# A change to a kernel

A Trainium2 kernel in raw Bass. Each change is traced through the code before it is run; then its result is given, and at the end why.

## The inputs

From the reference program:

~~~python
D_MODEL = 1024
BATCH = 1
SEQ = 512
DEPTH = 2
DEC_BATCH = 8
DEC_SEQ = 16
PAST_LEN = 128
CHUNK = 64
Q_BLOCK = 128
N_EVEN = (DEPTH + 1) // 2
N_ODD = DEPTH // 2
D_FF = ((8 * D_MODEL // 3 + 127) // 128) * 128
EPS = 1e-6
NEG_INF = -1e30
LRU_W = D_MODEL // 2
LRU_BLOCKS = 8
LRU_BLOCK = LRU_W // LRU_BLOCKS
LRU_C = 8.0
CONV_W = 4
FOX_HEADS = 8
FOX_DH = (D_MODEL // 2) // FOX_HEADS
FOX_W = FOX_HEADS * FOX_DH
EVEN_MIX_W = LRU_W + FOX_W
EVEN_PROJ = 2 * LRU_W + 3 * FOX_W + FOX_HEADS
DIFF_HEADS = 8
DIFF_DH = D_MODEL // (2 * DIFF_HEADS)
DIFF_W = DIFF_HEADS * 2 * DIFF_DH
ROT_DIM = DIFF_DH // 4
ROPE_THETA = 500000.0
kernel_name = 'streaming_hybrid_rglru_fox_diffattn_step'
_drawn_inputs = setup_inputs
def setup_inputs(seed: int = 0) -> dict:
    key = jax.random.key(seed)
    ks = jax.random.split(key, 24)
    nrm = jax.random.normal
    f32 = jnp.float32
    u = jax.random.uniform(ks[18], (N_EVEN, LRU_W), f32, 0.9, 0.999)
    s = u ** (1.0 / LRU_C)
    return {
        'x_prompt': nrm(ks[0], (BATCH, SEQ, D_MODEL), f32),
        'x_sample': nrm(ks[1], (DEC_BATCH, DEC_SEQ, D_MODEL), f32),
        'cache_fox_k': nrm(ks[2], (N_EVEN, DEC_BATCH, PAST_LEN, FOX_HEADS, FOX_DH), f32),
        'cache_fox_v': nrm(ks[3], (N_EVEN, DEC_BATCH, PAST_LEN, FOX_HEADS, FOX_DH), f32),
        'cache_fox_logf': jax.nn.log_sigmoid(2.0 + 0.5 * nrm(ks[4], (N_EVEN, DEC_BATCH, PAST_LEN, FOX_HEADS), f32)),
        'state_lru_h': 0.5 * nrm(ks[5], (N_EVEN, DEC_BATCH, LRU_W), f32),
        'state_lru_conv': nrm(ks[6], (N_EVEN, DEC_BATCH, CONV_W - 1, LRU_W), f32),
        'cache_diff_k': nrm(ks[7], (N_ODD, DEC_BATCH, PAST_LEN, DIFF_HEADS, 2 * DIFF_DH), f32),
        'cache_diff_v': nrm(ks[8], (N_ODD, DEC_BATCH, PAST_LEN, DIFF_HEADS, 2 * DIFF_DH), f32),
        'norm_g': 1.0 + 0.05 * nrm(ks[9], (DEPTH, 6, D_MODEL), f32),
        'w_ffn_in': nrm(ks[10], (DEPTH, 2, D_MODEL, 2 * D_FF), f32) * D_MODEL ** -0.5,
        'w_ffn_out': nrm(ks[11], (DEPTH, 2, D_FF, D_MODEL), f32) * D_FF ** -0.5,
        'w_in_even': nrm(ks[12], (N_EVEN, D_MODEL, EVEN_PROJ), f32) * D_MODEL ** -0.5,
        'b_fox_f': 2.0 + 0.5 * nrm(ks[13], (N_EVEN, FOX_HEADS), f32),
        'lru_conv_w': nrm(ks[14], (N_EVEN, CONV_W, LRU_W), f32) * CONV_W ** -0.5,
        'lru_conv_b': 0.01 * nrm(ks[15], (N_EVEN, LRU_W), f32),
        'lru_w_gates': nrm(ks[16], (N_EVEN, LRU_BLOCKS, LRU_BLOCK, 2 * LRU_BLOCK), f32) * LRU_BLOCK ** -0.5,
        'lru_b_gates': 0.01 * nrm(ks[17], (N_EVEN, LRU_BLOCKS, 2 * LRU_BLOCK), f32),
        'lru_lambda': jnp.log(s) - jnp.log1p(-s),
        'w_out_even': nrm(ks[19], (N_EVEN, EVEN_MIX_W, D_MODEL), f32) * EVEN_MIX_W ** -0.5,
        'w_in_odd': nrm(ks[20], (N_ODD, D_MODEL, 3 * DIFF_W), f32) * D_MODEL ** -0.5,
        'diff_lambda': 0.1 * nrm(ks[21], (N_ODD, 4, DIFF_DH), f32),
        'diff_subln_g': 1.0 + 0.05 * nrm(ks[22], (N_ODD, 2 * DIFF_DH), f32),
        'w_out_odd': nrm(ks[23], (N_ODD, DIFF_W, D_MODEL), f32) * DIFF_W ** -0.5,
    }
def setup_inputs(seed=0):
    import zlib
    import numpy as np
    out = dict(_drawn_inputs(seed))
    spreads = {}
    factors = {'lru_b_gates': 8.0}
    for name, (base, spread) in spreads.items():
        noise = np.random.default_rng([zlib.crc32(name.encode()), seed]).standard_normal(out[name].shape)
        drawn = base * np.exp(spread * noise) if base else spread * noise
        out[name] = jnp.asarray(drawn.astype(out[name].dtype))
    for name, factor in factors.items():
        out[name] = (out[name] * factor).astype(out[name].dtype)
    return out
~~~

## The kernel

This version passes the check below. Parts that the changes do not touch are left out, as marked.

~~~python
from contextlib import ExitStack
import concourse.bass as bass
from concourse import mybir
F32 = mybir.dt.float32
F32R = mybir.dt.float32r
ACT = mybir.ActivationFunctionType
ALU = mybir.AluOpType
AX = mybir.AxisListType
P = 128
EPS = 1e-6
D = 1024
KD = D // P
SEQ = 512
NS, TS = 8, 16
PAST = 128
TOK = SEQ + NS * TS
NT = TOK // P
# ... lines 18 to 24 stand in the diff
DH = 64
CW = 4
UP = CW - 1 + SEQ
US = CW - 1 + TS
# ... lines 29 to 32 left out
BW = 512
SLOT = BW + TOK
C_ID, C_UT, C_ONE, C_SL, C_NT, C_NC, C_UB = (i * P for i in (0, 1, 2, 5, 6, 7, 8))
# ... lines 36 to 38 left out
C_ALL = C_NS + TS
R_BUF, R_H0, R_CW, R_CB, R_LAM, R_BR, R_BI = 0, 24, 32, 36, 37, 38, 39
R_ALL = 40
UNITS = {}
# ... lines 43 to 46 left out
    UNITS[_name] = _at
    _at += _n
RESULT = [(UNITS[_n], KD if _n[1] == "O" else KF) for _n in ("B0", "EO", "B1", "B2", "OO", "B3")]
CHUNKS = {"A0": 0, "EG": KF, "A1": KF + CL, "A2": 2 * KF + CL, "A3": 3 * KF + CL}
XT = {"pre0": 0, "pre1": 5, "yE": 10, "pre2": 15, "pre3": 20, "pre4": 25, "yO": 30, "pre5": 35}
# ... lines 52 to 55 left out
def build_trunk(nc, a, o):
    ctx = ExitStack()
    with ctx:
        def sb(name, shape, dt=F32):
            return ctx.enter_context(nc.sbuf_tensor(name, shape, dt))
        def sem(name):
            return ctx.enter_context(nc.semaphore(name))
        x = sb("x", [P, NT, D])
        tok = sb("tok", [P, NT, D])
        xT_hi = sb("xT_hi", [P, KD, TOK], F32R)
        xT_lo = sb("xT_lo", [P, KD, TOK], F32R)
        raw = sb("raw", [P, 4, D])
        w_hi = sb("w_hi", [P, 2, SLOT], F32R)
        w_lo = sb("w_lo", [P, 2, SLOT], F32R)
        gain = sb("gain", [P, 2, D])
        arena = sb("arena", [P, 3 * NT * D])
        att = sb("att", [P, 3456])
        scratch = sb("scratch", [P, D])
        con = sb("con", [P, C_ALL])
        par = sb("par", [P, CL, R_ALL])
        small = sb("small", [P, 512])
        ps = ctx.enter_context(nc.psum_tensor("ps", [P, 8, 512], F32))
        psf = ps[:, :, :].rearrange("p b n -> p (b n)")
# ... lines 79 to 97 left out
        bfb = small[:, 136:144]
        lsz, lst1, lst2, lst3 = (small[:, 144 + 44 * i:188 + 44 * i] for i in range(4))
# ... lines 100 to 107 left out
        lo_done = sem("lo_done")
        used = sem("used")
        a_mm = sem("a_mm")
        silu_done = sem("silu_done")
        h_done = sem("h_done")
        m_mm = sem("m_mm")
        m_out = sem("m_out")
# ... lines 115 to 120 left out
        xt_ps = sem("xt_ps")
        xt_hi, xt_lo = sem("xt_hi"), sem("xt_lo")
        vs, ss_, gs = sem("vector_step"), sem("scalar_step"), sem("pool_step")
        t_mm, t_out = sem("t_mm"), sem("t_out")
# ... lines 125 to 131 stand in the diff
        e_abs, e_exp = sem("e_abs"), sem("e_exp")
        cq_mm, cq_done = sem("cq_mm"), sem("cq_done")
        conv_done, gate_mm = sem("conv_done"), sem("gate_mm")
        r_done, i_done, a_done, t_done = sem("r_done"), sem("i_done"), sem("a_done"), sem("t_done")
# ... lines 136 to 152 left out
        pt_mm, pt_done, pv_mm, o_done = sem("pt_mm"), sem("pt_done"), sem("pv_mm"), sem("o_done")
# ... lines 154 to 156 left out
        gate = view(arena, CL * UW, CL, TOK)
        at = CL * UW + CL * TOK
        vE = view(arena, at, NT, LW)
        qTE = view(arena, at + NT * LW, CL, TOK)
        kTE = view(arena, at + 2 * NT * LW, CL, TOK)
        at += 3 * NT * LW
        w_gate = view(arena, at, CL, 2, P)
# ... lines 164 to 171 stand in the diff
        hl_rows = view(arena, at + 488, LW)
        prow = view(att, 0, LW)
        wf_raw = view(att, LW, KD, NH)
        lam_in = view(att, 576, 4, DH)
# ... lines 176 to 181 stand in the diff
        kTO = view(arena, 2 * NT * D, KD, TOK)
        rot = [view(att, 640 * i, NT, 2 * NH, 8) for i in range(4)]
        sub_g = gain[:, 0, 0:P]
        negc = view(scratch, 0, 2, 512)
        stE = view(att, 0, 3, 512)
        ptE = view(att, 2048, 2, 4, P)
        pO = view(att, 0, 3, 2, 512)
        ptO = gain[:, 1, :].rearrange("p (a b c) -> p a b c", a=2, b=4)
        kts = [view(att, 1152 * i, KD, PAST + TS) for i in range(2)]
# ... lines 191 to 196 left out
        def bank(b, n=512, at=0):
            return ps[:, b, at:at + n]
        def out_bank(n, t):
            return (5 * n + t) % 8
        def sp_unit(sp, u, it, src):
            if it is not None or u >= 4:
                sp.wait_ge(lo_done, (u - 3) + 4 * it if it is not None else u - 3)
            dst = raw[:, u % 4, 0:src.shape[-1]] if len(src.shape) == 2 else \
                raw[:, u % 4, :].rearrange("p (k n) -> p k n", n=P)
            sp.dma_start(dst, src).then_inc(raw_in[u % 4], 16)
        def sp_pairs(sp, name, w, stride, pairs):
            u0 = UNITS[name]
# ... lines 209 to 236 left out
        def sp_caches(sp, odd):
            w = (1 + odd) * 512
            kc, vc = (a["cache_diff_k"], a["cache_diff_v"]) if odd else (a["cache_fox_k"], a["cache_fox_v"])
            for s in range(NS):
                if s == 0:
                    sp.wait_ge(lo_done, UNITS["OO"] if odd else UNITS["EO"])
# ... lines 243 to 250 left out
        def _(sp):
# ... lines 252 to 266 left out
            for t in range(NT):
                sp.wait_ge(x_done, 5 * 5 + t + 1)
                dst = o["y_prompt"][0, t * P:(t + 1) * P, :] if t < NP else \
                    o["y_sample"].rearrange("s t d -> (s t) d")
                sp.dma_start(dst, x[:, t, :]).then_inc(out_sem, 16)
            sp.wait_ge(out_sem, 16 * NT)
        def act_hi(act, u, it, n):
            act.wait_ge(raw_in[u % 4], 16 * (u // 4 + 1) + (0 if it is None else 16 * it))
            if it is not None or u >= 2:
                act.wait_ge(used, u - 1 if it is None else (u - 1) + 4 * it)
            return nc.scalar.activation(w_hi[:, u % 2, 0:n], raw[:, u % 4, 0:n], ACT.Copy)
        def dve_lo(dve, u, it, n):
            dve.wait_ge(hi_done, u + 1 if it is None else (u + 1) + 4 * it)
# ... lines 280 to 284 left out
        def act_hi_b(act, u, it, k):
            act_hi(act, u, it, BW)
            nc.scalar.activation(w_hi[:, u % 2, BW:SLOT], at_chunk(k, it), ACT.Copy).then_inc(hi_done, 1)
        def dve_lo_b(dve, u, it, k):
            dve_lo(dve, u, it, BW)
            nc.vector.tensor_tensor(w_lo[:, u % 2, BW:SLOT], at_chunk(k, it),
                                    w_hi[:, u % 2, BW:SLOT].bitcast(F32), ALU.subtract).then_inc(lo_done, 1)
        def reg(base, it, per):
            return base if it is None else base + it * per
        def half_ready(eng, u0, c0, c, it, which, half):
            if half == 0:
                eng.wait_ge(a_mm, reg(2 * (c0 + c) + which + 1, it, 4))
            else:
                eng.wait_ge(used, reg(u0 + 2 * c + which + 1, it, 4))
        FFN_A = ["A0", "A1", "A2", "A3"]
        def act_ffn(act, f, tail):
            u0, c0, b0 = UNITS["A%d" % f], CHUNKS["A%d" % f], UNITS["B%d" % f]
            def gate_half(c, it, half):
                w = HALVES[half][1]
                half_ready(act, u0, c0, c, it, 0, half)
                if it is not None or c0 + c > 0:
                    act.wait_ge(h_done, reg(2 * (c0 + c - 1) + half + 1, it, 4))
                nc.scalar.activation(silu[:, half, 0:w], bank(4 * (c % 2) + half, w), ACT.Silu).then_inc(silu_done, 1)
            def chunk(c, it):
                act_hi(act, u0 + 2 * c + 2, it, D).then_inc(hi_done, 1)
                gate_half(c, it, 0)
                gate_half(c, it, 1)
                act_hi(act, u0 + 2 * c + 3, it, D).then_inc(hi_done, 1)
# ... lines 313 to 322 left out
            act.wait_ge(h_done, 2 * (c0 + KF))
# ... lines 324 to 337 left out
        def dve_ffn(dve, f):
            u0, c0, b0 = UNITS["A%d" % f], CHUNKS["A%d" % f], UNITS["B%d" % f]
            def hidden_half(c, it, half):
                at0, w = HALVES[half]
                half_ready(dve, u0, c0, c, it, 1, half)
                dve.wait_ge(silu_done, reg(2 * (f * KF + c) + half + 1, it, 4))
                dst = hid[:, c, at0:at0 + w] if it is None else \
                    hid[:, bass.ds(it * 2 + c, 1), at0:at0 + w].rearrange("p a n -> p (a n)")
                nc.vector.tensor_tensor(dst, silu[:, half, 0:w], bank(4 * (c % 2) + 2 + half, w),
                                        ALU.mult).then_inc(h_done, 1)
            def chunk(c, it):
                dve_lo(dve, u0 + 2 * c + 2, it, D).then_inc(lo_done, 1)
                hidden_half(c, it, 0)
                hidden_half(c, it, 1)
                dve_lo(dve, u0 + 2 * c + 3, it, D).then_inc(lo_done, 1)
# ... lines 353 to 362 left out
            dve.wait_ge(h_done, 2 * (c0 + KF))
            for k in range(1, 4):
                dve_lo_b(dve, b0 + k, None, k)
            with dve.Fori(1, KF // 4, 1) as it:
                for k in range(4):
                    dve_lo_b(dve, b0 + k, it, k)
            for k in range(4 * (KF // 4), KF):
                dve_lo_b(dve, b0 + k, None, k)
            for k in range(2):
                dve_lo_b(dve, b0 + KF + k, None, k)
# ... lines 373 to 400 stand in the diff
                chunk(1, it)
        def pe_row_unit(pe, u, it, k, lhs, banks, start, stop, before=None, done=None):
            pe.wait_ge(lo_done, reg(u + 1, it, 2))
            wh, wl = w_hi[:, u % 2, 0:BW], w_lo[:, u % 2, 0:BW]
            for t in range(NT):
                if before:
                    before(t)
                xh, xl = lhs(u, k, t)
                dst = bank(banks[t])
                nc.tensor.matmul(dst, xl, wh, start=start, stop=False)
                nc.tensor.matmul(dst, xh, wl, start=False, stop=False)
                mm = nc.tensor.matmul(dst, xh, wh, start=False, stop=stop)
# ... lines 413 to 418 stand in the diff
        def xt_lhs(u, k, t):
            return xT_hi[:, k, t * P:(t + 1) * P], xT_lo[:, k, t * P:(t + 1) * P]
        def pe_ffn_out(pe, f, p):
            b0, c_end = UNITS["B%d" % f], CHUNKS["A%d" % f] + KF
            for n in range(2):
                banks = [out_bank(n, t) for t in range(NT)]
                u = b0 + n * KF
                def free(t):
                    if n == 0 and t in (0, 4):
                        pe.wait_ge(h_done, 2 * c_end - (2 if t == 0 else 0))
                    if n == 1 and banks[t] < 5:
                        pe.wait_ge(m_out, 10 * p + banks[t] + 1)
                pe_row_unit(pe, u, None, 0, slot_lhs, banks, True, False, before=free)
                pe_row_unit(pe, u + 1, None, 1, slot_lhs, banks, False, False)
# ... lines 433 to 440 stand in the diff
                    act.wait_ge(m_mm, 4 * (2 * p + n) + t + 1)
                else:
                    act.wait_ge(used, RESULT[p][0] + RESULT[p][1] * (n + 1))
                nc.scalar.activation(tok[:, t, n * BW:(n + 1) * BW], bank(out_bank(n, t)), ACT.Copy).then_inc(m_out, 1)
        last_square = []
        def act_norm(act, p, nxt=None):
            def square_after(done, count):
# ... lines 448 to 450 left out
            def sq_m(t):
                act_result(act, p, 1, [t])
                act.wait_ge(m_out, 10 * p + 5 + t + 1)
# ... lines 454 to 475 left out
        def pool_norm(pool, p):
            def inv(t, src, dst, ready, count, done):
                pool.wait_ge(ready, count)
                nc.gpsimd.tensor_scalar(vtmp[:, t:t + 1], src[:, t:t + 1], 1.0 / D, EPS, ALU.mult, ALU.add).then_inc(gs, 1)
                pool_count[0] += 1
                pool.wait_ge(gs, pool_count[0])
                nc.gpsimd.tensor_tensor(dst[:, t:t + 1], vtmp[:, t:t + 1], nhalf, ALU.pow).then_inc(done, 1)
# ... lines 483 to 487 left out
        def dve_norm(dve, p, nxt=None):
            def post(t):
# ... lines 490 to 494 left out
                nc.vector.scalar_tensor_tensor(x[:, t, :], tok[:, t, :], STEP[p], x[:, t, :],
                                               ALU.mult, ALU.add).then_inc(x_done, 1)
            def pre(t):
# ... lines 498 to 502 left out
            for t in range(NT + 2):
                if t < NT and p >= 0:
                    post(t)
                if p < 5:
                    if 1 <= t <= NT:
                        pre(t - 1)
                    if t >= 2:
                        dve_xt(dve, "pre%d" % (p + 1), t - 2, t - 2)
# ... lines 511 to 518 stand in the diff
                pe.wait_ge(tok_ready, READY[name] + j + 1)
# ... lines 520 to 538 stand in the diff
                pool.wait_ge(x_done, 5 * p)
            if p == 4:
                pool.wait_ge(tok_ready, READY["yO"] + NT)
            pool.dma_start(gain[:, 0, :], a["norm_g"][GAIN_POST[p][0], GAIN_POST[p][1]].partition_broadcast(P))\
                .then_inc(gpost_in, 16)
        def pool_gain_pre(pool, p):
            if p:
                pool.wait_ge(tok_ready, READY["pre%d" % (p - 1)] + NT)
# ... lines 547 to 551 left out
        def link(dve, ins):
            vcount[0] += 1
            ins.then_inc(vs, 1)
            dve.wait_ge(vs, vcount[0])
# ... lines 556 to 559 left out
        def pe_blocks(pe, name, first, blocks, t0, start=None, between=None):
            def one(b, it):
                def free(t):
                    if start and it is None and b == 0:
                        start(t)
                    elif t0 or b or it is not None:
                        pe.wait_ge(t_out, reg(t0 + 5 * (b - 1) + t + 1, it, 5))
                for k in range(KD):
                    u = UNITS[name] + (first + b) * KD + k
                    pe.wait_ge(lo_done, reg(u + 1, it, KD))
                    wh, wl = w_hi[:, u % 2, 0:BW], w_lo[:, u % 2, 0:BW]
                    for t in range(NT):
                        if k == 0:
                            free(t)
                        xh, xl = xt_lhs(u, k, t)
# ... lines 575 to 579 left out
                    mm.then_inc(used, 1)
# ... lines 581 to 589 left out
        def act_blocks(act, name, dests, t0, scales, before):
            for b in range(len(dests)):
                for k in range(2, KD + (2 if b + 1 < len(dests) else 0)):
                    act_hi(act, UNITS[name] + b * KD + k, None, BW).then_inc(hi_done, 1)
                before(b)
                act_block_out(act, name, b, dests[b], t0, scales[b])
        def act_block_out(act, name, b, dest, t0, scale):
            for t in range(NT):
                if t < NT - 1:
                    act.wait_ge(t_mm, 4 * (t0 // 5 + b) + t + 1)
                else:
                    act.wait_ge(used, UNITS[name] + (b + 1) * KD)
                nc.scalar.activation(dest(t), bank(t), ACT.Copy, scale=scale).then_inc(t_out, 1)
        def dve_units(dve, u0, count):
            with dve.Fori(0, count // 4, 1) as it:
                for j in range(4):
                    dve_lo(dve, u0 + j, it, BW).then_inc(lo_done, 1)
            for j in range(4 * (count // 4), count):
                dve_lo(dve, u0 + j, None, BW).then_inc(lo_done, 1)
# ... lines 609 to 614 left out
        def dve_tr(dve, i, dst):
            dve.wait_ge(tr_mm, i + 1)
            nc.vector.tensor_copy(dst, bank(5 + i % 2).rearrange("p (c n) -> p c n", n=P)).then_inc(tr_out, 1)
        def pe_mix_out(pe, name, p, y):
            for n in range(2):
                banks = [out_bank(n, t) for t in range(NT)]
                def free(t):
                    if n == 0 and t == 0:
                        pe.wait_ge(xt_lo, XT[y] + NT)
                        if y == "yE":
# ... lines 625 to 634 stand in the diff
                act_hi(act, u0 + i, None, BW).then_inc(hi_done, 1)
            act_result(act, p, 0)
            for i in range(KD + 2, 2 * KD):
                act_hi(act, u0 + i, None, BW).then_inc(hi_done, 1)
# ... lines 639 to 703 left out
        def act_sample(act, odd):
            kT, v, n = kv(odd)
            sp_, sat = s_sp[odd], s_sat[odd]
            for s in range(NS + 1):
                g = NS * odd + s
                if s < NS:
# ... lines 710 to 714 left out
                    nc.scalar.activation(kts[s % 2][:, 0:n, 0:PAST], psf[:, 0:n * P].rearrange("p (c t) -> p c t", t=PAST),
                                         ACT.Copy).then_inc(kt_done, 1)
# ... lines 717 to 723 left out
                if s:
# ... lines 725 to 728 left out
                    nc.scalar.activation(sat, bank(7, 2 * P).rearrange("p (j n) -> p j n", j=2),
                                         ACT.Copy).then_inc(sat_done, 1)
        def dve_sample(dve, odd):
# ... lines 732 to 770 left out
            def normalize(s):
# ... lines 772 to 778 left out
                if odd:
# ... lines 780 to 783 left out
                    nc.vector.scalar_tensor_tensor(mine, sp_[:, 0, P:P + TS], rinv[:, 0, j:j + 1], sp_[:, 1, P:P + TS],
                                                   ALU.mult, ALU.add).then_inc(sa_done, 1)
# ... lines 786 to 812 left out
            dst = tok[:, NP, :] if odd else tok[:, NP, LW:D]
# ... lines 814 to 818 left out
        NSTEP = NP * NH
        def sc_bank(n, odd):
            return 2 * (n % 2) if odd else (0, 1, 7)[n % 3]
        def pe_prompt(pe, odd):
            st = steps(odd)
            g0 = NSTEP * odd
            for j in range(NSTEP + 3):
# ... lines 826 to 866 left out
                if j >= 3:
# ... lines 868 to 870 left out
                    if n >= 2:
                        pe.wait_ge(o_done, g - 1)
# ... lines 873 to 880 left out
        def act_prompt(act, odd):
            st = steps(odd)
            g0 = NSTEP * odd
            for j in range(NSTEP + 2):
                if j < NSTEP:
# ... lines 886 to 888 left out
                    if not odd and i == 0:
# ... lines 890 to 894 left out
                        nc.scalar.activation(negc[:, h % 2, :], bank(6), ACT.Copy).then_inc(nc_done, 1)
# ... lines 896 to 909 left out
                if j >= 2:
# ... lines 911 to 917 left out
                    nc.scalar.activation(pt, bank((4 if odd else 2) + n % 2, w).rearrange("p (k n) -> p k n", n=P),
                                         ACT.Copy).then_inc(pt_done, 1)
        def dve_prompt(dve, odd):
            st = steps(odd)
            g0 = NSTEP * odd
            def scores(n, i, h):
# ... lines 924 to 938 left out
                nc.vector.scalar_tensor_tensor(s_t[:, 0:w], bank(sc_bank(n, odd), w), cq[:, i, h:h + 1],
                                               negc[:, h % 2, 0:w], ALU.add, ALU.add).then_inc(s_read, 1)
# ... lines 941 to 944 left out
            def combine(n, i, h):
# ... lines 946 to 954 left out
                nc.vector.scalar_tensor_tensor(p1, p1, rinv[:, 0, r], p2, ALU.mult, ALU.add).then_inc(c_done, 1)
            def out(n, i, h):
                g = g0 + n
                dve.wait_ge(pv_mm, g + 1)
                if odd:
                    nc.vector.tensor_copy(tok[:, i, h * P:(h + 1) * P], bank(6 + n % 2, P)).then_inc(o_done, 1)
                else:
                    dve.wait_ge(c_done, g + 1)
                    nc.vector.tensor_scalar(tok[:, i, LW + h * DH:LW + (h + 1) * DH], bank(4 + n % 2, DH),
                                            rinv[:, 0, n % 4:n % 4 + 1], None, ALU.mult).then_inc(o_done, 1)
# ... lines 965 to 975 left out
        def dve_subnorm(dve, t):
            if t < NP:
                dve.wait_ge(o_done, NSTEP + (t + 1) * NH)
# ... lines 979 to 985 left out
            nc.vector.tensor_reduce(s_ss, sq.rearrange("p (h d) -> p h d", d=P), AX.X, ALU.add).then_inc(sq_done, 1)
# ... lines 987 to 996 left out
        def dve_even_pairs(dve):
            u0, c0 = UNITS["EG"], CHUNKS["EG"]
# ... lines 999 to 1002 left out
            for c in range(CL):
                n = D if c + 1 < CL else BW
                dve_lo(dve, u0 + 2 * c + 2, None, n).then_inc(lo_done, 1)
                for half in range(2):
                    at0, w = HALVES[half]
# ... lines 1008 to 1013 left out
                for half in range(2):
                    at0, w = HALVES[half]
                    half_ready(dve, u0, c0, c, None, 1, half)
                    nc.vector.tensor_copy(gate[:, c, at0:at0 + w], bank(4 * (c % 2) + 2 + half, w)).then_inc(h_done, 1)
                dve_lo(dve, u0 + 2 * c + 3, None, n).then_inc(lo_done, 1)
                dve.wait_ge(h_done, 2 * (c0 + c + 1))
                dve_conv(dve, c)
                if c == CL - 1:
                    dve_lo(dve, UNITS["ET"] + 2, None, BW).then_inc(lo_done, 1)
                dve_gelu(dve, c)
        def act_even_pairs(act):
            for c in range(CL):
                n = D if c + 1 < CL else BW
                for j in range(2):
                    act_hi(act, UNITS["EG"] + 2 * c + 2 + j, None, n).then_inc(hi_done, 1)
                if c:
                    act_gelu(act, c - 1)
            act_hi(act, UNITS["ET"] + 2, None, BW).then_inc(hi_done, 1)
# ... lines 1032 to 1045 stand in the diff
                for b in range(i + 1):
                    mm = nc.tensor.matmul(bank(7, NH, 64 + i * NH), con[:, C_UT:C_UT + P] if b == i else ones,
# ... lines 1048 to 1057 stand in the diff
            dve.wait_ge(e_exp, 1)
            link(dve, nc.vector.tensor_scalar(lst1, lst2, 2.0, None, ALU.add))
            link(dve, nc.vector.reciprocal(lst1, lst1))
            link(dve, nc.vector.tensor_tensor(lst1, lst2, lst1, ALU.mult))
            link(dve, nc.vector.tensor_tensor(lst3, lst1, lst1, ALU.mult))
            link(dve, nc.vector.tensor_scalar(lst2, lst3, 1.0 / 17, None, ALU.mult))
            for k in range(15, 1, -2):
                link(dve, nc.vector.scalar_tensor_tensor(lst2, lst2, 1.0 / k, lst3, ALU.add, ALU.mult))
            nc.vector.tensor_scalar(lst3, lsz, 0.0, None, ALU.min)
            link(dve, nc.vector.scalar_tensor_tensor(lst2, lst2, 1.0, lst1, ALU.add, ALU.mult))
            link(dve, nc.vector.scalar_tensor_tensor(ls_all, lst2, -2.0, lst3, ALU.mult, ALU.add))
# ... lines 1069 to 1075 stand in the diff
            cp, cs = conv_u[:, c, 0:SEQ], samples(conv_u[:, c, :])
            w0, b0 = par[:, c, R_CW:R_CW + 1], par[:, c, R_CB:R_CB + 1]
            nc.vector.tensor_scalar(cp, up, w0, b0, ALU.mult, ALU.add)
            link(dve, nc.vector.tensor_scalar(cs, us, w0, b0, ALU.mult, ALU.add))
            for j in range(1, CW):
                up, us = lru_u(c, j)
                wj = par[:, c, R_CW + j:R_CW + j + 1]
                nc.vector.scalar_tensor_tensor(cp, up, wj, cp, ALU.mult, ALU.add)
                step = nc.vector.scalar_tensor_tensor(cs, us, wj, cs, ALU.mult, ALU.add)
# ... lines 1085 to 1092 left out
        def act_gelu(act, c):
            act.wait_ge(gz_done, c + 1)
            nc.scalar.activation(gelu_g[:, c, :], gelu_g[:, c, :], ACT.Sigmoid, scale=1.5957691216057308).then_inc(gs_done, 1)
        def pe_gates(pe, c):
            pe.wait_ge(conv_done, c + 1)
            if c == 0:
                pe.wait_ge(wg_in, 64)
                pe.wait_ge(e_abs, 1)
            else:
                pe.wait_ge(i_done, c)
            for j, cut in ((0, 512), (1, P)):
                lo_at, hi_at = ((5, 0), (6, 0)) if j == 0 else ((6, 512 - P), (7, 0))
                nc.tensor.matmul(bank(lo_at[0], cut, lo_at[1]), w_gate[:, c, j, :], conv_u[:, c, 0:cut], start=True, stop=True)
                mm = nc.tensor.matmul(bank(hi_at[0], TOK - cut, hi_at[1]), w_gate[:, c, j, :], conv_u[:, c, cut:TOK],
                                      start=True, stop=True)
            mm.then_inc(gate_mm, 1)
# ... lines 1109 to 1114 stand in the diff
            if m == K_AT:
                pe.wait_ge(i_done, CL)
                pe_cumulate(pe)
                pe.wait_ge(t_out, 5)
                for t in range(NT):
                    pe_tr(pe, t, tok[:, t, LW:D])
# ... lines 1121 to 1124 left out
        def act_lru(act, c, step):
# ... lines 1126 to 1133 left out
            elif step == 1:
                act.wait_ge(r_done, c + 1)
                if c == 0:
                    act.wait_ge(logf_done, 1)
                nc.scalar.activation(t_c, r_c, ACT.Tanh, scale=cl_t[:, c:c + 1]).then_inc(t_done, 1)
                act.wait_ge(t_done, c + 1)
                nc.scalar.activation(r_c, r_c, ACT.Exp, scale=cl_a[:, c:c + 1]).then_inc(a_done, 1)
            else:
# ... lines 1142 to 1153 stand in the diff
                for c in range(CL):
                    for step in range(3):
                        if LRU_AT[c][step] == m:
                            act_lru(act, c, step)
            act_block_out(act, "ET", 2, dests[2][0], 0, dests[2][1])
            act.wait_ge(ya_done, CL)
# ... lines 1160 to 1168 stand in the diff
                            dve_lru(dve, c, step)
                if m == K_AT + 2:
                    dve.wait_ge(cq_mm, 1)
                    nc.vector.tensor_copy(cq, bank(7, NP * NH, 64).rearrange("p (t h) -> p t h", h=NH)).then_inc(cq_done, 1)
# ... lines 1173 to 1178 left out
            nc.vector.tensor_tensor(xT_lo[:, 0:CL, :], gate, xT_hi[:, 0:CL, :].bitcast(F32),
                                    ALU.subtract).then_inc(lru_end, 1)
        def dve_lru(dve, c, step):
# ... lines 1182 to 1201 left out
            else:
# ... lines 1203 to 1208 left out
                nc.vector.tensor_copy(hl[:, c, 1:9].unsqueeze(2), samples(t_c)[:, :, TS - 1:TS]).then_inc(hl_ready, 1)
# ... lines 1210 to 1215 left out
        def rope(dve, k):
# ... lines 1217 to 1224 left out
            nc.vector.tensor_tensor(x1, rot[0], rot[1], ALU.subtract)
            nc.vector.tensor_tensor(x2, rot[2], rot[3], ALU.add).then_inc(rope_done, 1)
        def tile_of(t, n):
            return t[:, :, n * P:(n + 1) * P]
        A, E, O = (lambda f: (UNITS["A%d" % f], D)), (UNITS["EG"], D), (UNITS["OT"], BW)
        @block.scalar
        def _(act):
            act.dma_start(con[:, :], a["consts"]).then_inc(con_in, 16)
# ... lines 1233 to 1239 stand in the diff
            act_even_pairs(act)
            act_even_blocks(act)
            act_sample(act, 0)
            act.wait_ge(hl_ps, 1)
            nc.scalar.activation(hl_rows[0:64, :], ps[0:64, 7, :], ACT.Copy).then_inc(hl_copied, 1)
# ... lines 1245 to 1270 left out
        def _(dve):
            dve.wait_ge(par_in, 16 * 9)
            link(dve, nc.vector.tensor_tensor(lam_pr, lam_in[:, 0:4:2, :], lam_in[:, 1:4:2, :], ALU.mult))
            nc.vector.tensor_reduce(lamc[:, 0:2], lam_pr, AX.X, ALU.add).then_inc(lam_sum, 1)
            dve.wait_ge(lam_exp, 1)
            link(dve, nc.vector.tensor_tensor(lamc[:, 0:1], lamc[:, 2:3], lamc[:, 3:4], ALU.subtract))
# ... lines 1277 to 1283 stand in the diff
            dve_ffn(dve, 0)
            dve_norm(dve, 0, E)
            dve_even_pairs(dve)
# ... lines 1287 to 1320 left out
        def _(pe):
            pe.wait_ge(con_in, 16)
            pe.wait_ge(par_in, 16 * 9)
            for c in range(CL):
# ... lines 1325 to 1339 stand in the diff
            pe_sample(pe, 0)
            pe_last_rows(pe)
            pe_prompt(pe, 0)
            pe.wait_ge(o_done, NSTEP)
# ... lines 1344 to 1356 stand in the diff
                for j in range(2):
                    pe_tr(pe, 10 + 2 * t + j, tok[:, t, j * BW:(j + 1) * BW])
            pe_blocks(pe, "OT", 3, 3, 30)
            pe.wait_ge(rope_done, 2)
            for t in range(NT):
                for j in range(2):
                    pe_tr(pe, 20 + 2 * t + j, tok[:, t, j * BW:(j + 1) * BW])
            pe_sample(pe, 1)
            pe_prompt(pe, 1)
# ... lines 1366 to 1373 stand in the diff
            rows = [(R_BUF, 24, a["state_lru_conv"][0].rearrange("s j c -> (s j) c")),
                    (R_H0, NS, a["state_lru_h"][0]), (R_CW, CW, a["lru_conv_w"][0]),
                    (R_CB, 1, a["lru_conv_b"]), (R_LAM, 1, a["lru_lambda"])]
# ... lines 1377 to 1380 left out
            pool.dma_start(wf_raw, a["w_in_even"][0].rearrange("(k p) n -> p k n", p=P)[:, :, 2 * LW + 3 * LW:])\
                .then_inc(par_in, 16)
            pool.dma_start(bfb, a["b_fox_f"][0].partition_broadcast(P)).then_inc(par_in, 16)
# ... lines 1384 to 1395 left out
            pool.wait_ge(lo_done, UNITS["EG"])
# ... lines 1397 to 1405 left out
            def store(name, tile, done):
                pool.dma_start(o["p_" + name][0, 0].rearrange("(t p) h d -> p t (h d)", p=P), tile[:, 0:NP, :])\
                    .then_inc(done, 16)
                pool.dma_start(o["s_" + name][0].rearrange("s t h d -> (s t) (h d)"), tile[:, NP, :]).then_inc(done, 16)
# ... lines 1410 to 1413 left out
            pool.wait_ge(logf_done, 1)
# ... lines 1415 to 1417 left out
            for name, r, n, form in [("p_lru_h", 0, 1, None), ("s_lru_h", 1, NS, None),
                                     ("p_lru_conv", 9, 3, "s j c -> (s j) c"), ("s_lru_conv", 12, 24, "s j c -> (s j) c")]:
                dst = o[name][0]
                pool.dma_start(dst.rearrange(form) if form else dst, hl_rows[r:r + n, :]).then_inc(out_sem2, 16)
# ... lines 1422 to 1435 left out
            for k in range(NT):
                pool.wait_ge(sq_done, k + 1)
                nc.gpsimd.tensor_scalar(s_ss, s_ss, 1.0 / P, EPS, ALU.mult, ALU.add).then_inc(gs, 1)
                pool_count[0] += 1
                pool.wait_ge(gs, pool_count[0])
                nc.gpsimd.tensor_tensor(s_rs, s_ss, nhalf.to_broadcast([P, NH]), ALU.pow).then_inc(srs_done, 1)
# ... lines 1442 to 1489 left out
~~~

## The check

Each version is built for the chip and then run in the instruction-level simulator with its race detector on. The run must end, and the outputs must be finite and agree with the reference within bounds. A version can fail by a data race, a semaphore race, a deadlock, NaN or inf, wrong values, a read of memory that it has not written, or a refusal by the build. The simulator fills memory that was never written with NaN and refuses most reads of bytes that still belong to an earlier tile.

## Change 1, to the kernel above

~~~diff
--- before.py
+++ after.py
@@ -18,7 +18,7 @@
 NP = SEQ // P
 FF = 2816
 KF = FF // P
-HALVES = [(0, 384), (384, 256)]
+HALVES = [(0, 256), (256, 384)]
 LW = 512
 CL = LW // P
 NH = 8
@@ -125,7 +125,8 @@
         tr_mm, tr_out = sem("tr_mm"), sem("tr_out")
         rope_done = sem("rope_done")
         k_out, v_out = sem("k_out"), sem("v_out")
-        f_mm, logf_done = sem("f_mm"), sem("logf_done")
+        f_mm, f_out, ft_mm = sem("f_mm"), sem("f_out"), sem("ft_mm")
+        logf_done = sem("logf_done")
         par_ps, par_done = sem("par_ps"), sem("par_done")
         wg_in = sem("wg_in")
         wf_hi_done, wf_lo_done = sem("wf_hi_done"), sem("wf_lo_done")
@@ -164,8 +165,7 @@
         at += 2 * CL * P
         lfp = view(arena, at, NS, NH)
         prod = view(arena, at + 64, P)
-        wf_hi = sb("wf_hi", [P, KD, NH], F32R)
-        wf_lo = sb("wf_lo", [P, KD, NH], F32R)
+        wf = sb("wf", [P, KD, 2 * NH], F32R)
         nlb = view(arena, at + 192, P)
         lfp_b = view(arena, at + 320, P)
         lgn = view(arena, at + 448, NT, NH)
@@ -176,6 +176,7 @@
         lam_pr = view(att, 832, 2, DH)
         conv_u, gelu_g = kTE, qTE
         r_c, i_c, t_c = (view(att, TOK * i, TOK) for i in range(3))
+        f_rows = att[0:2 * NH, 3 * TOK:4 * TOK]
         hl = view(scratch, LW, CL, P)
         vO = view(arena, 0, NT, D)
         qTO = view(arena, NT * D, KD, TOK)
@@ -373,28 +374,41 @@
             with dve.Fori(0, KF // 4, 1) as it:
                 for k in range(4):
                     dve_lo_b(dve, b0 + KF + 2 + k, it, k + 2)
-        def pe_pairs(pe, name, xt, chunks):
+        def pe_norm(pe, p, tiles=range(NT)):
+            for t in tiles:
+                if t == 1 and p:
+                    pe.wait_ge(m_out, 10 * (p - 1) + 8)
+                pe_xt(pe, "pre%d" % p, t, t)
+        def pe_pairs(pe, name, p, chunks):
             u0, c0 = UNITS[name], CHUNKS[name]
+            def product(c, it, which, half):
+                u = u0 + 2 * c + which
+                at0, w = HALVES[half]
+                if half == 0:
+                    pe.wait_ge(lo_done, reg(u + 1, it, 4))
+                if which == 0 and (it is not None or c0 + c >= 2):
+                    pe.wait_ge(h_done, reg(2 * (c0 + c - 2) + half + 1, it, 4))
+                dst = bank(4 * (c % 2) + 2 * which + half, w)
+                for k in range(KD):
+                    wh = w_hi[:, u % 2, k * P:(k + 1) * P]
+                    wl = w_lo[:, u % 2, k * P:(k + 1) * P]
+                    xh, xl = xT_hi[:, k, at0:at0 + w], xT_lo[:, k, at0:at0 + w]
+                    nc.tensor.matmul(dst, wl, xh, start=(k == 0), stop=False)
+                    nc.tensor.matmul(dst, wh, xl, start=False, stop=False)
+                    mm = nc.tensor.matmul(dst, wh, xh, start=False, stop=(k == KD - 1))
+                mm.then_inc((a_mm, used)[half], 1)
             def chunk(c, it):
                 for which in range(2):
-                    u = u0 + 2 * c + which
-                    pe.wait_ge(lo_done, reg(u + 1, it, 4))
                     for half in range(2):
-                        at0, w = HALVES[half]
-                        if it is None and c == 0 and which == 0:
-                            pe.wait_ge(xt_lo, xt + (3, 5)[half])
-                        if which == 0 and (it is not None or c0 + c >= 2):
-                            pe.wait_ge(h_done, reg(2 * (c0 + c - 2) + half + 1, it, 4))
-                        dst = bank(4 * (c % 2) + 2 * which + half, w)
-                        for k in range(KD):
-                            wh = w_hi[:, u % 2, k * P:(k + 1) * P]
-                            wl = w_lo[:, u % 2, k * P:(k + 1) * P]
-                            xh, xl = xT_hi[:, k, at0:at0 + w], xT_lo[:, k, at0:at0 + w]
-                            nc.tensor.matmul(dst, wl, xh, start=(k == 0), stop=False)
-                            nc.tensor.matmul(dst, wh, xl, start=False, stop=False)
-                            mm = nc.tensor.matmul(dst, wh, xh, start=False, stop=(k == KD - 1))
-                        mm.then_inc((a_mm, used)[half], 1)
-            chunk(0, None)
+                        product(c, it, which, half)
+            pe_norm(pe, p, range(0, 3))
+            pe.wait_ge(xt_lo, XT["pre%d" % p] + 2)
+            product(0, None, 0, 0)
+            pe_norm(pe, p, range(3, 5))
+            product(0, None, 1, 0)
+            pe.wait_ge(xt_lo, XT["pre%d" % p] + NT)
+            product(0, None, 0, 1)
+            product(0, None, 1, 1)
             chunk(1, None)
             with pe.Fori(1, chunks // 2, 1) as it:
                 chunk(0, it)
@@ -413,6 +427,20 @@
                 if done is not None and t < NT - 1:
                     mm.then_inc(done, 1)
             mm.then_inc(used, 1)
+        def pe_last_units(pe, u, k, lhs, banks):
+            pe.wait_ge(lo_done, u + 2)
+            for t in range(NT):
+                dst = bank(banks[t])
+                for j in range(2):
+                    wh, wl = w_hi[:, (u + j) % 2, 0:BW], w_lo[:, (u + j) % 2, 0:BW]
+                    xh, xl = lhs(u + j, k + j, t)
+                    nc.tensor.matmul(dst, xl, wh, start=False, stop=False)
+                    nc.tensor.matmul(dst, xh, wl, start=False, stop=False)
+                    mm = nc.tensor.matmul(dst, xh, wh, start=False, stop=(j == 1))
+                    if t == NT - 1:
+                        mm.then_inc(used, 1)
+                    elif j == 1:
+                        mm.then_inc(m_mm, 1)
         def slot_lhs(u, k, t):
             at0 = BW + t * P
             return w_hi[:, u % 2, at0:at0 + P], w_lo[:, u % 2, at0:at0 + P]
@@ -433,8 +461,11 @@
                 with pe.Fori(1, KF // 2 - 1, 1) as it:
                     pe_row_unit(pe, u, it, 0, slot_lhs, banks, False, False)
                     pe_row_unit(pe, u + 1, it, 1, slot_lhs, banks, False, False)
-                pe_row_unit(pe, u + KF - 2, None, 0, slot_lhs, banks, False, False)
-                pe_row_unit(pe, u + KF - 1, None, 1, slot_lhs, banks, False, True, done=m_mm)
+                if n == 0:
+                    pe_row_unit(pe, u + KF - 2, None, 0, slot_lhs, banks, False, False)
+                    pe_row_unit(pe, u + KF - 1, None, 1, slot_lhs, banks, False, True, done=m_mm)
+                else:
+                    pe_last_units(pe, u + KF - 2, 0, slot_lhs, banks)
         def act_result(act, p, n, tiles=range(NT)):
             for t in tiles:
                 if t < NT - 1:
@@ -511,8 +542,8 @@
                 if t == 3 and nxt:
                     for u in range(nxt[0], nxt[0] + 2):
                         dve_lo(dve, u, None, nxt[1]).then_inc(lo_done, 1)
-        def xt_bank(i):
-            return (2 + 2 * (i % 2)) * 512
+        def xt_bank(j):
+            return (4 + 2 * (j % 2)) * 512
         def pe_xt(pe, name, j, t, c0=0):
             i = XT[name] + j
             if name in READY:
@@ -520,19 +551,19 @@
             if i >= 2:
                 pe.wait_ge(xt_lo, i - 1)
             for c in range(c0, KD):
-                mm = nc.tensor.transpose(psf[:, xt_bank(i) + c * P:xt_bank(i) + (c + 1) * P],
+                mm = nc.tensor.transpose(psf[:, xt_bank(j) + c * P:xt_bank(j) + (c + 1) * P],
                                          tok[:, t, c * P:(c + 1) * P], ident)
             mm.then_inc(xt_ps, 1)
-        def xt_src(i, c0):
-            return psf[:, xt_bank(i) + c0 * P:xt_bank(i) + D].rearrange("p (c n) -> p c n", n=P)
+        def xt_src(j, c0):
+            return psf[:, xt_bank(j) + c0 * P:xt_bank(j) + D].rearrange("p (c n) -> p c n", n=P)
         def act_xt(act, name, j, t, c0=0):
             i = XT[name] + j
             act.wait_ge(xt_ps, i + 1)
-            nc.scalar.activation(xT_hi[:, c0:KD, t * P:(t + 1) * P], xt_src(i, c0), ACT.Copy).then_inc(xt_hi, 1)
+            nc.scalar.activation(xT_hi[:, c0:KD, t * P:(t + 1) * P], xt_src(j, c0), ACT.Copy).then_inc(xt_hi, 1)
         def dve_xt(dve, name, j, t, c0=0):
             i = XT[name] + j
             dve.wait_ge(xt_hi, i + 1)
-            nc.vector.tensor_tensor(xT_lo[:, c0:KD, t * P:(t + 1) * P], xt_src(i, c0),
+            nc.vector.tensor_tensor(xT_lo[:, c0:KD, t * P:(t + 1) * P], xt_src(j, c0),
                                     xT_hi[:, c0:KD, t * P:(t + 1) * P].bitcast(F32), ALU.subtract).then_inc(xt_lo, 1)
         def pool_gain_post(pool, p):
             if p:
@@ -625,10 +656,11 @@
                             pe.wait_ge(lru_end, 1)
                     if n == 1 and banks[t] < 5:
                         pe.wait_ge(m_out, 10 * p + banks[t] + 1)
-                for k in range(KD):
+                for k in range(KD - 2 * n):
                     u = UNITS[name] + n * KD + k
                     pe_row_unit(pe, u, None, k, xt_lhs, banks, k == 0, k == KD - 1,
                                 before=free if k == 0 else None, done=m_mm if k == KD - 1 else None)
+            pe_last_units(pe, UNITS[name] + 2 * KD - 2, KD - 2, xt_lhs, banks)
         def act_mix_out(act, name, p):
             u0 = UNITS[name]
             for i in range(KD + 2):
@@ -1032,14 +1064,22 @@
             act_gelu(act, CL - 1)
         def pe_forget(pe):
             pe.wait_ge(wf_lo_done, 1)
+            for half, (at0, w) in enumerate(HALVES):
+                for k in range(KD):
+                    for j, xt in enumerate((xT_lo, xT_hi)):
+                        mm = nc.tensor.matmul(ps[0:2 * NH, 5 + half, 0:w], wf[:, k, :], xt[:, k, at0:at0 + w],
+                                              start=(k == 0 and j == 0), stop=(k == KD - 1 and j == 1))
+            mm.then_inc(f_mm, 1)
+        def act_forget(act):
+            act.wait_ge(f_mm, 1)
+            for half, (at0, w) in enumerate(HALVES):
+                nc.scalar.activation(f_rows[:, at0:at0 + w], ps[0:2 * NH, 5 + half, 0:w], ACT.Copy).then_inc(f_out, 1)
+        def pe_forget_turn(pe):
+            pe.wait_ge(f_out, 2)
             for t in range(NT):
-                for k in range(KD):
-                    xh, xl = xt_lhs(0, k, t)
-                    dst = bank(7, NH, t * NH)
-                    nc.tensor.matmul(dst, xl, wf_hi[:, k, :], start=(k == 0), stop=False)
-                    nc.tensor.matmul(dst, xh, wf_lo[:, k, :], start=False, stop=False)
-                    mm = nc.tensor.matmul(dst, xh, wf_hi[:, k, :], start=False, stop=(k == KD - 1))
-            mm.then_inc(f_mm, 1)
+                mm = nc.tensor.transpose(bank(7, 2 * NH, t * 2 * NH), f_rows[:, t * P:(t + 1) * P],
+                                         con[0:2 * NH, C_ID:C_ID + 2 * NH])
+            mm.then_inc(ft_mm, 1)
         def pe_cumulate(pe):
             pe.wait_ge(logf_done, 1)
             for i in range(NP):
@@ -1048,10 +1088,11 @@
                                           lgf[:, b, :], start=(b == 0), stop=(b == i))
             mm.then_inc(cq_mm, 1)
         def dve_forget(dve):
-            dve.wait_ge(f_mm, 1)
-            nc.vector.tensor_tensor(lsz[:, 0:NT * NH].rearrange("p (t h) -> p t h", h=NH),
-                                    bank(7, NT * NH).rearrange("p (t h) -> p t h", h=NH),
-                                    bfb.unsqueeze(1).to_broadcast([P, NT, NH]), ALU.add)
+            dve.wait_ge(ft_mm, 1)
+            logits = lsz[:, 0:NT * NH].rearrange("p (t h) -> p t h", h=NH)
+            parts = bank(7, NT * 2 * NH).rearrange("p (t j h) -> p t j h", j=2, h=NH)
+            link(dve, nc.vector.tensor_tensor(logits, parts[:, :, 1, :], bfb.unsqueeze(1).to_broadcast([P, NT, NH]), ALU.add))
+            nc.vector.tensor_tensor(logits, logits, parts[:, :, 0, :], ALU.add)
             link(dve, nc.vector.tensor_copy(lsz[:, NT * NH:].unsqueeze(2), par[:, :, R_LAM:R_LAM + 1]))
             link(dve, nc.vector.tensor_scalar(lst1, lsz, -1.0, None, ALU.mult))
             nc.vector.tensor_tensor(lst1, lsz, lst1, ALU.max).then_inc(e_abs, 1)
@@ -1069,7 +1110,7 @@
             nc.vector.tensor_scalar(cl_a, ls_all[:, NT * NH:], 8.0, None, ALU.mult)
             nc.vector.tensor_scalar(cl_t, ls_all[:, NT * NH:], -8.0, None, ALU.mult)
             nc.vector.tensor_scalar(lgn, lgf, -1.0, None, ALU.mult).then_inc(logf_done, 1)
-        LRU_AT = [(3, 4, 5), (6, 7, 10), (11, 12, 13), (14, 15, 18)]
+        LRU_AT = [(4, 5, 6), (7, 10, 11), (12, 13, 14), (15, 18, 19)]
         K_AT, Q_AT = 20, 22
         def dve_conv(dve, c):
             up, us = lru_u(c, 0)
@@ -1109,6 +1150,8 @@
         def pe_between(pe, m):
             if m == 0:
                 pe_forget(pe)
+            if m == 1:
+                pe_forget_turn(pe)
             for c in range(CL):
                 if m == LRU_AT[c][0] - 2:
                     pe_gates(pe, c)
@@ -1142,12 +1185,14 @@
                 act.wait_ge(m2_done, c + 1)
                 nc.scalar.activation(t_c, t_c, ACT.Sqrt).then_inc(m_done, 1)
         def act_even_blocks(act):
-            act.wait_ge(e_abs, 1)
-            nc.scalar.activation(lst2, lst1, ACT.Exp, scale=-1.0).then_inc(e_exp, 1)
+            act_forget(act)
             dests = [(lambda t: tok[:, t, LW:D], 1.0), (lambda t: tok[:, t, 0:LW], DH ** -0.5),
                      (lambda t: vE[:, t, :], 1.0)]
             for m in range(3, 3 * KD):
                 act_hi(act, UNITS["ET"] + m, None, BW).then_inc(hi_done, 1)
+                if m == 3:
+                    act.wait_ge(e_abs, 1)
+                    nc.scalar.activation(lst2, lst1, ACT.Exp, scale=-1.0).then_inc(e_exp, 1)
                 if m % KD == 1 and m > KD:
                     b = m // KD - 1
                     act_block_out(act, "ET", b, dests[b][0], 0, dests[b][1])
@@ -1160,9 +1205,10 @@
             nc.scalar.activation(xT_hi[:, 0:CL, :], gate, ACT.Copy).then_inc(ya_hi, 1)
         def dve_even_blocks(dve):
             link(dve, nc.vector.memset(hl, 0.0))
-            dve_forget(dve)
             for m in range(3, 3 * KD):
                 dve_lo(dve, UNITS["ET"] + m, None, BW).then_inc(lo_done, 1)
+                if m == 3:
+                    dve_forget(dve)
                 for c in range(CL):
                     for step in range(3):
                         if LRU_AT[c][step] == m:
@@ -1233,7 +1279,7 @@
             act.wait_ge(par_in, 16 * 9)
             act.wait_ge(lam_sum, 1)
             nc.scalar.activation(lamc[:, 2:4], lamc[:, 0:2], ACT.Exp).then_inc(lam_exp, 1)
-            nc.scalar.activation(wf_hi[:, :, :], wf_raw, ACT.Copy).then_inc(wf_hi_done, 1)
+            nc.scalar.activation(wf[:, :, 0:NH], wf_raw, ACT.Copy).then_inc(wf_hi_done, 1)
             act_norm(act, -1, A(0))
             act_ffn(act, 0, 0)
             act_norm(act, 0, E)
@@ -1277,7 +1323,7 @@
             link(dve, nc.vector.tensor_scalar(lamc[:, 0:1], lamc[:, 0:1], LAM_INIT, None, ALU.add))
             nc.vector.tensor_scalar(lamc[:, 1:2], lamc[:, 0:1], -1.0, None, ALU.mult)
             dve.wait_ge(wf_hi_done, 1)
-            nc.vector.tensor_tensor(wf_lo[:, :, :], wf_raw, wf_hi[:, :, :].bitcast(F32), ALU.subtract).then_inc(wf_lo_done, 1)
+            nc.vector.tensor_tensor(wf[:, :, NH:], wf_raw, wf[:, :, 0:NH].bitcast(F32), ALU.subtract).then_inc(wf_lo_done, 1)
             dve.wait_ge(par_ps, 1)
             nc.vector.tensor_copy(par[:, :, :], bank(7, CL * R_ALL).rearrange("p (c r) -> p c r", r=R_ALL)).then_inc(par_done, 1)
             dve_norm(dve, -1, A(0))
@@ -1325,15 +1371,10 @@
                 mm = nc.tensor.transpose(bank(7, R_ALL, c * R_ALL), prow[0:R_ALL, c * P:(c + 1) * P],
                                          con[0:R_ALL, C_ID:C_ID + R_ALL])
             mm.then_inc(par_ps, 1)
-            def norm(p):
-                for t in range(NT):
-                    pe_xt(pe, "pre%d" % p, t, t)
-            norm(0)
             pe.wait_ge(par_done, 1)
-            pe_pairs(pe, "A0", XT["pre0"], KF)
+            pe_pairs(pe, "A0", 0, KF)
             pe_ffn_out(pe, 0, 0)
-            norm(1)
-            pe_pairs(pe, "EG", XT["pre1"], CL)
+            pe_pairs(pe, "EG", 1, CL)
             pe_blocks(pe, "ET", 0, 3, 0,
                       lambda t: pe.wait_ge(h_done, 2 * (CHUNKS["EG"] + CL) - (0 if t == 4 else 2)),
                       lambda m: pe_between(pe, m))
@@ -1344,13 +1385,11 @@
             for t in range(NT):
                 pe_xt(pe, "yE", t, t, CL)
             pe_mix_out(pe, "EO", 1, "yE")
-            norm(2)
-            pe_pairs(pe, "A1", XT["pre2"], KF)
+            pe_pairs(pe, "A1", 2, KF)
             pe_ffn_out(pe, 1, 2)
-            norm(3)
-            pe_pairs(pe, "A2", XT["pre3"], KF)
+            pe_pairs(pe, "A2", 3, KF)
             pe_ffn_out(pe, 2, 3)
-            norm(4)
+            pe_norm(pe, 4)
             pe_blocks(pe, "OT", 0, 3, 15, lambda t: pe.wait_ge(xt_lo, XT["pre4"] + NT))
             pe.wait_ge(rope_done, 1)
             for t in range(NT):
@@ -1366,8 +1405,7 @@
             for j in range(NT):
                 pe_xt(pe, "yO", j, (j + NP) % NT)
             pe_mix_out(pe, "OO", 4, "yO")
-            norm(5)
-            pe_pairs(pe, "A3", XT["pre5"], KF)
+            pe_pairs(pe, "A3", 5, KF)
             pe_ffn_out(pe, 3, 5)
         @block.gpsimd
         def _(pool):
~~~

### Trace

1. Hunks in order.
   - HALVES becomes (0,256),(256,384).
   - New semaphores f_out and ft_mm.
   - One `wf` [P,KD,16] F32R replaces wf_hi and wf_lo.
   - New `f_rows` = att[0:16, 1920:2560].
   - `pe_norm`, and `pe_pairs` split into `product`, with transposes interleaved into chunk 0.
   - `pe_last_units` for the last two units of the n=1 output, in the FFN and in mix-out.
   - `xt_bank(j)`: banks 4-5 or 6-7, by j instead of i.
   - The forget path becomes product, ACT copy, transpose, DVE add.
   - LRU_AT is shifted; `dve_forget` and the exp move to m == 3.
   - The PE main program is rewired, and the par_done wait goes before the first transposes.

2. HALVES. Tiles 0-1 are half 0; tiles 2-4 are half 1. `silu[:, half, 0:w]` already carried w=384, so its row holds either half, and a 384-column fp32 output fits one bank. `hid` and `gate` use at0 and w. Lines 1008 to 1013 are left out, so how they consume HALVES in the u split cannot be checked.

3. Chunk 0 order: (which 0, half 0), (1, 0), (0, 1), (1, 1). The banks are 0, 2, 1, 3. The h_done wait occurs only for which 0; h_done of a half follows the reads of both banks of that half. The half 1 products lack a lo_done wait, but the half 0 products of both units came earlier on PE.

4. Does half 0 see its data? `xt_lo >= XT+2` means tiles 0 and 1 are written in lo, and lo follows hi. Half 1 waits for XT+NT. Both are covered.

5. Is bank 0 free at `product(0, None, 0, 0)`? The previous n=1 output used banks 5,6,7,0,1 with m_out offsets 6 to 10, so bank 0 needs offset 9 (tile 3), while PE has waited explicitly only for offset 8. In `dve_norm`, loop t=3 issues post(3), pre(2), then dve_xt of tile 1, whose increment makes XT+2. Post(3) normalises tile 3 of tok, whose statistics come from ACT after `act.wait_ge(m_out, 10 * p + 5 + t + 1)` with t=3, i.e. offset 9. So XT+2 follows the bank 0 read. Bank 1 (offset 10) is behind XT+NT. The wait lines inside post are left out, but its input cannot exist earlier.

6. Transpose banks. j=0 writes 4,5: these need offsets 5 and 6, and tile 0's tok_ready follows offset 6. j=1 writes 6,7: offset 8, waited for explicitly as `10 * (p - 1) + 8`; p=1 gives 8, p=4 gives 38, p=5 gives 48. j=2 reuses 4,5 after xt_lo >= i-1, which covers j=0. j=3 and j=4 follow likewise. Chunk 0 occupies 0-3, so transposes 3 and 4 do not meet it; chunk 1 takes 4-7 after XT+NT. For p=0, bank 7 held the parameter transposes, and par_done now stands ahead.

7. Could the interleaving hang? PE waits for lo_done of A's first two units before transposes 3 and 4. DVE makes those at t=3, before pre(3) at t=4. In the earlier order, too, tile 3's transpose needed pre(3), hence those hi parts, so ACT must issue them before act_xt(3). No cycle is added.

8. yE with c0=CL writes only the upper bank of each pair: bank 5 or 7. PE waits `o_done, NSTEP` first; bank 5 was the PV bank and bank 7 a score bank, read before that. pre4 is followed by `pe_blocks`, which waits XT+NT before bank 0, so bank 4 is free too.

9. yO writes all of 4-7. After `pe_prompt(1)` there is no o_done wait printed. Banks 4,5 held P transposes, whose ACT reads precede the PV matmuls through pt_done. Banks 6,7 are PV outputs, read by `nc.vector.tensor_copy(tok[...], bank(6 + n % 2, P))`, the last at n=30,31. j=1 is tile 0 and is gated by tok_ready READY+2. If DVE issues the subnorms after dve_prompt, that increment follows the last copies, the Trainium skill giving VectorE's queue as strict FIFO. The caller of dve_subnorm is left out, so this is the least protected place, but no printed line shows a conflict.

10. `pe_last_units`. It waits lo_done u+2, so both slots are loaded. The hi of unit u+1 needs only unit u-1 used, so no cycle arises. For t=0..3, m_mm rises after j=1; at t=4, used rises twice, first when unit u's last read completes. MATMULs complete in program order per the Trainium skill. ACT's t=4 wait, RESULT base + count*2, is met. Mix-out runs k=0..5 for n=1, then k=6,7; start occurs at k=0 and stop at j=1.

11. `wf`: ACT writes columns 0:8 and DVE 8:16 after wf_hi_done; PE waits wf_lo_done. Products give 16 rows: x·w_hi on 0-7 and x·w_lo on 8-15, over both xT_lo and xT_hi. Their sum is the logit, with one extra lo·lo term.

12. Banks 5,6 at m=0: unit 0 of ET has waited at t=4 for full h_done, so EG's banks are read. ACT copies both halves into f_rows (f_out 2); PE transposes [16,128] tiles into bank 7 columns 16t with a 16x16 identity; operands are F32 throughout. f_rows lies above r_c, i_c, t_c (0-1919). Of the later att users, kts and ptE follow through e_abs and the LRU chain. Lines 154 to 156 and 191 to 196 could place other views there; the printed ones do not collide in time.

13. `dve_forget`: parts index 1 plus bias, linked, then plus index 0. Each add has one PSUM input. The second add is followed by a linked copy before lsz is read, and later linked completions cover it on the FIFO queue. e_abs then comes after the bank 7 reads.

14. Deadlock check. PE m=1 waits f_out, which ACT gives after f_mm (m=0). ACT's act_hi(ET+3) needs used ET+2, i.e. unit 1, issued before pe_forget_turn. DVE m=3: lo, then ft_mm, then e_abs; ACT then does the exp. PE m=2 runs pe_gates(0), waiting e_abs; everything it needs is already issued. LRU c=0 at 4,5,6; gates for c=1,2,3 at PE m=5,10,13, each needing i_done from ACT m=4,7,12. Block outputs at ACT m=9 and 17 need units 7 and 15 only. The last step is m=19, before K_AT=20. gates(0) rewrites banks 5-7 after f_out and e_abs. Closed.

15. Forecast: every printed path closes. The riskiest new access is bank 0 in the early product, closed by `xt_lo, XT + 2` lying after post(3) on DVE. Residual doubt is yO on banks 6,7 and the unseen att views. The version is expected to pass.

Verdict before the run: it passes the check (chance of passing: 77 in 100).

### Result

The version failed with a data race.

~~~text
PsumBankConflict: PSUM bank conflict (core 0): PE WRITE(ps) and the earlier DVE READ(ps) both use PSUM bank 6, partitions 0-31, and nothing orders them: the earlier instruction is DVE instruction #1551 and engine PE is only synchronized with DVE instructions through #1550.
Prior Instruction I-6792 : DVE TensorCopy wait:S[pv_mm]>=63 out=[dt.float32@tok_set+3840:[[5120, 128], [1, 128]]] in=[dt.float32@ps_set+3072:[[4096, 128], [1, 128]]]  update:S[o_done]++1
Current Instruction I-12837 :  PE Matmult wait:S[xt_lo]>=30 out=[dt.float32@ps_set+3072:[[4096, 128], [1, 128]]] in=[dt.float32@con_set:[[1248, 128], [1, 128]], dt.float32@tok_set:[[5120, 128], [1, 128]]] start_tensor_calc=True stop_tensor_calc=True is_transpose=True tile_size=(128, 128) tile_position=(0, 0) 
~~~

## Trying a fix

The message sets a PE transpose into bank 6 (`ps` offset 3072 = 6 * 512) against an earlier DVE copy. The copy waits `pv_mm` >= 63, so g = 62 and n = 30, and it writes tile 3, head 6. The PE line waits `xt_lo` >= 30, so i = 31: `yO`, j = 1, tile 0. PE's last `o_done` wait in `pe_prompt` is g - 1 = 62 at n = 31, which covers only n = 29. Step 9 relied on `tok_ready`, but tile 0's subnorm needs only `o_done` >= 40 and likely runs before the last copies. The new `xt_bank(j)` set this off by sending odd j to banks 6 and 7; the old one used banks 2 to 5. PE needs `o_done` >= 2 * NSTEP = 64, covering n = 30 and 31. Before j = 1 is enough, since j = 0 touches only banks 4 and 5.

~~~diff
--- before.py
+++ after.py
@@ -1404,4 +1404,6 @@
             pe_prompt(pe, 1)
             for j in range(NT):
+                if j == 1:
+                    pe.wait_ge(o_done, 2 * NSTEP)
                 pe_xt(pe, "yO", j, (j + NP) % NT)
             pe_mix_out(pe, "OO", 4, "yO")
~~~

The count 64 is the final value of `o_done`, 32 per prompt pass, so the wait orders both bank 6 and bank 7 behind their last copies. All PV matmuls stand earlier on PE, so DVE can reach 64 unless it waits for the j = 1 transpose first, which is unlikely. `yE` already has its `o_done` wait. The remaining `OO` and `A3` code repeats `EO`, `A1` and `A2`, which ran clean; a fault there or wrong final values is the residual risk. Chance of passing: 90 in 100.

The patched version passed the check.

The run confirms that the `o_done` wait orders banks 6 and 7 and brings no deadlock; the patched version was not run on a chip. It is a cure. It gives up only the overlap of the j = 1 transposes with the last two copies, and keeps the whole change. That tile 0's subnorm runs before those copies remains a guess at left-out lines.

## Why change 1 failed

The deciding rule is on the Trainium skill's PSUM page: two engines that access one bank and quadrant at once collide, and a colliding read can return wrong data. Input readiness supplies that order only where its increment comes after the last read of the bank, and here it did not. Before the change, `(2 + 2 * (i % 2)) * 512` kept the "yO" transposes off the PV banks altogether. A chip is exposed, though whether the two accesses overlap in time there is not known.

The trace in hindsight. Step 9 found the place and closed it wrongly. It said "If DVE issues the subnorms after dve_prompt, that increment follows the last copies" and let an unproved condition carry the pass. Step 15 then left it as residual doubt, while its "every printed path closes" was false.

Step 7 also has a false statement: only the first unit's `lo_done` wait stands before transposes 3 and 4, because `product(0, None, 1, 0)`, which waits for the second unit, comes after `pe_norm(pe, p, range(3, 5))`. That slip is harmless, since PE waits for less there than the step assumed.

The contrast with step 8 was available: the even path has `pe.wait_ge(o_done, NSTEP)` before its "yE" transposes, while the odd path had no such wait before "yO". Step 9's reasoning for banks 4 and 5 at j=0 agrees with the result: the patched version adds no wait there and passes.

To carry over. When a change moves PSUM scratch to other banks, list for every call site the last access of another engine to the new banks and the semaphore counts the writer has waited for. A wait that makes the input tile ready covers the final reads of the output bank only if its increment is ordered after them.
